# A change to a kernel

A Trainium2 kernel in raw Bass. Each change is traced through the code before it is run; then its result is given, and at the end why.

## The inputs

From the reference program:

~~~python
D_MODEL = 1024
BATCH = 1
SEQ = 512
DEPTH = 2
GRID_W = 64
CTX_LEN = 256
N_MIXERS = 2
HEAD_DIM = 64
N_Q_HEADS = D_MODEL // HEAD_DIM
N_KV_HEADS = N_Q_HEADS // 4
GQA_GROUP = N_Q_HEADS // N_KV_HEADS
Q_DIM = N_Q_HEADS * HEAD_DIM
KV_DIM = N_KV_HEADS * HEAD_DIM
WINDOW = 128
ATTN_BLOCK = 128
ROPE_THETA = 10000.0
ROPE_AXIS_DIM = HEAD_DIM // 2
CONV_WIDTH = 3
D_FF_DENSE = 2816
N_EXPERTS = 8
TOP_K = 2
D_FF_EXPERT = 3584
MOE_BLOCK = 128
LN_EPS = 1e-5
MASK_VALUE = -1e30
DEEPNORM_ALPHA = (2 * DEPTH) ** 0.25
DEEPNORM_BETA = (8 * DEPTH) ** -0.25
N_ATTN_LAYERS = (DEPTH + N_MIXERS - 1) // N_MIXERS
N_CONV_LAYERS = DEPTH // N_MIXERS
N_DENSE_LAYERS = (DEPTH + 1) // 2
N_MOE_LAYERS = DEPTH // 2
kernel_name = 'hybrid_window_gqa_shortconv_moe_dit'
_drawn_inputs = setup_inputs
def setup_inputs(seed: int = 0) -> dict:
    key = jax.random.key(seed)
    ks = jax.random.split(key, 22)
    D = D_MODEL
    def nrm(k, shape, scale):
        return jax.random.normal(k, shape, jnp.float32) * scale
    return {
        'x': nrm(ks[0], (BATCH, SEQ, D), 1.0),
        'c': nrm(ks[1], (BATCH, D), 1.0),
        'ctx': nrm(ks[2], (BATCH, CTX_LEN, D), 1.0),
        'c_ctx': nrm(ks[3], (D,), 1.0),
        'w_mod': nrm(ks[4], (DEPTH, D, 6 * D), 0.5 * D ** -0.5),
        'b_mod': nrm(ks[5], (DEPTH, 6 * D), 0.01),
        'ln_g': 1.0 + nrm(ks[6], (DEPTH, 2, D), 0.02),
        'ln_b': nrm(ks[7], (DEPTH, 2, D), 0.02),
        'attn_w_qkv': nrm(ks[8], (N_ATTN_LAYERS, D, Q_DIM + 2 * KV_DIM), D ** -0.5),
        'attn_w_o': nrm(ks[9], (N_ATTN_LAYERS, Q_DIM, D), Q_DIM ** -0.5 * DEEPNORM_BETA),
        'attn_sink': nrm(ks[10], (N_ATTN_LAYERS, N_Q_HEADS), 0.5),
        'conv_w_in': nrm(ks[11], (N_CONV_LAYERS, D, 3 * D), D ** -0.5),
        'conv_w': nrm(ks[12], (N_CONV_LAYERS, CONV_WIDTH, D), CONV_WIDTH ** -0.5),
        'conv_w_out': nrm(ks[13], (N_CONV_LAYERS, D, D), D ** -0.5 * DEEPNORM_BETA),
        'ffn_w1': nrm(ks[14], (N_DENSE_LAYERS, D, D_FF_DENSE), D ** -0.5),
        'ffn_w3': nrm(ks[15], (N_DENSE_LAYERS, D, D_FF_DENSE), D ** -0.5),
        'ffn_w2': nrm(ks[16], (N_DENSE_LAYERS, D_FF_DENSE, D), D_FF_DENSE ** -0.5 * DEEPNORM_BETA),
        'moe_router': nrm(ks[17], (N_MOE_LAYERS, D, N_EXPERTS), D ** -0.5),
        'moe_w1': nrm(ks[18], (N_MOE_LAYERS, N_EXPERTS, D, D_FF_EXPERT), D ** -0.5),
        'moe_w3': nrm(ks[19], (N_MOE_LAYERS, N_EXPERTS, D, D_FF_EXPERT), D ** -0.5),
        'moe_w2': nrm(ks[20], (N_MOE_LAYERS, N_EXPERTS, D_FF_EXPERT, D), D_FF_EXPERT ** -0.5 * DEEPNORM_BETA),
    }
def setup_inputs(seed=0):
    import zlib
    import numpy as np
    out = dict(_drawn_inputs(seed))
    spreads = {}
    factors = {'ctx': 6.689, 'c_ctx': 3.238, 'b_mod': 6.411, 'attn_sink': 64.0}
    for name, (base, spread) in spreads.items():
        noise = np.random.default_rng([zlib.crc32(name.encode()), seed]).standard_normal(out[name].shape)
        drawn = base * np.exp(spread * noise) if base else spread * noise
        out[name] = __import__('jax').numpy.asarray(drawn.astype(out[name].dtype))
    for name, factor in factors.items():
        out[name] = (out[name] * factor).astype(out[name].dtype)
    return out
~~~

## The kernel

This version passes the check below. Parts that the changes do not touch are left out, as marked.

~~~python
from contextlib import ExitStack, contextmanager
import concourse.bass as bass
from concourse import mybir
F32 = mybir.dt.float32
F32R = mybir.dt.float32r
I32 = mybir.dt.int32
U32 = mybir.dt.uint32
ALU = mybir.AluOpType
ACT = mybir.ActivationFunctionType
AX = mybir.AxisListType
P = 128
D = 1024
KD = D // P
T = 512
CTX = 256
HD = 64
NH = 16
NKV = 4
FF = 2816
NE = 8
FE = 3584
UNIT = 2048
BLK = 128
NBLK = T // BLK
WIN = 3 * BLK
NKEY = CTX + WIN
FF_PARTS = (8, 6, 8)
GROUPS = FE // 512
# ... lines 29 to 34 stand in the diff
SCALE = HD ** -0.5
MASKED = -1e30
DOWN6 = ([0, 1], [2, 3, 4], [5, 6, 7])
NPAIR = NBLK * NH // 2
# ... lines 39 to 50 left out
MOD_A = 8
MOD_E = 12
MOD_B = 4
N_MODB = 7
MOD_AT = {"dn0": 0, "up1": 1, "dn1": 2, "up2": 3, "up2b": 4, "co": 5}
SM = {}
# ... lines 57 to 59 left out
    SM[_n] = (_o, _o + _w)
# ... lines 61 to 63 left out
N_RC = 272
class Turns:
    def __init__(self):
        self.at, self.levels = {}, []
    def n(self, key):
        v = self.at.get(key, 0) + 1
        self.at[key] = v
        for i, per in self.levels:
            if per.get(key):
                v = i * per[key] + v
        return v
    def skip(self, key, k):
        self.at[key] = self.at.get(key, 0) + k
# ... lines 77 to 80 left out
    def loop(self, eng, count, per, start=0):
        before = dict(self.at)
# ... lines 83 to 91 left out
def program(nc, small, xT_in, ctxT_in, rope, maskin, rconst, lnrow, w_mod, w_pre, w_moe, out):
    with ExitStack() as ctx:
        def sem(name):
            return ctx.enter_context(nc.semaphore(name))
        base = 16512
        limit = 229344
        cur = [base]
        def put(name, shape, dt, at=None):
            size = 4
            for s in shape[1:]:
                size *= s
            off = cur[0] if at is None else at
            t = nc.alloc_sbuf_tensor_at(name, shape, dt, offset=off)
            if at is None:
                cur[0] += size
                assert cur[0] <= limit, (name, cur[0])
            else:
# ... lines 109 to 114 stand in the diff
        LO = [put(f"lo{i}", [P, UNIT], F32R) for i in range(3)]
        o_xz = cur[0]
        XZ = put("xz", [P, KD, T], F32)
        o_ah = cur[0]
# ... lines 119 to 125 stand in the diff
        SILC = put("silc", [P, KD, 2], F32)
        IDR = put("idr", [P, P], F32R)
        NRM = put("nrm", [P, NH], F32)
        NM = put("nm", [P, NH], F32)
# ... lines 130 to 134 left out
        cur[0] = (cur[0] + 63) // 64 * 64
        r2 = cur[0]
# ... lines 137 to 174 left out
        XTH = put("xth", [P, KD, CAP], F32R, o_xz)
        XTL = put("xtl", [P, KD, CAP], F32R, o_xz + 8192)
        XR = put("xr", [P, 4, D], F32, r2)
        RAW += [put(f"raw{i}", [P, UNIT], F32, r2 + 16384 + 8192 * (i - 4)) for i in (4, 5)]
        XG = put("xg", [P, 2, D], F32, r2 + 32768)
        HH = put("hh", [P, 2, CAP], F32R, r2 + 40960)
        HL = put("hl", [P, 2, CAP], F32R, r2 + 43008)
        SE = put("se", [P, 2, CAP], F32, r2 + 45056)
        HE = put("he", [P, 2, CAP], F32, r2 + 47104)
# ... lines 184 to 189 left out
        RT = put("rt", [P, N_RC], F32, r2 + 45088)
# ... lines 191 to 207 left out
        OH = put("oh", [P, 2, 4, NE], F32, o + 1504)
        MM = put("mm", [P, 4, NE], F32, o + 1760)
        DD = put("dd", [P, 4, 4], F32, o + 1888)
        PB = put("pb", [P, 4, NE], F32, o + 1952)
        PT1 = put("pt1", [P, 4, NE], F32, o + 2080)
        DF = put("df", [P, 2, 4], F32, o + 2208)
# ... lines 214 to 219 stand in the diff
        GA = put("ga", [P, 2, 4], F32, o + 32)
        RI = put("ri", [P, 16], I32, o + 64)
        assert o + 128 <= limit
        LNR = put("lnr", [P, 2, D], F32, base)
        G2R = put("g2r", [P, D], F32, base + 8192)
        DG = put("dg", [P, KD, P], F32, base + 12288)
        YG = [[put(f"yg{i}{c}", [P, D], F32, base + 16384 + 8192 * i + 4096 * c) for c in range(2)] for i in range(4)]
        ZF = [put(f"zf{i}", [P, D], F32, base + 49152 + 4096 * i) for i in range(4)]
        JUNK = [put(f"junk{i}", [P, D], F32, base + 65536 + 8704 * i) for i in range(2)]
        DGA = put("dga", [P, 8, P], F32, base + 69632)
        ST = put("st", [P, 2, 4], F32, base + 73728)
        STV = put("stv", [P, 4], F32, base + 73760)
        STR = put("str", [P, 4], F32, base + 73792)
# ... lines 233 to 239 stand in the diff
        raw_used = [sem(f"raw_used{i}") for i in range(6)]
        hi_ready = [sem(f"hi_ready{i}") for i in range(6)]
        unit_done = [sem(f"unit_done{i}") for i in range(3)]
        pair_free = [sem(f"pair_free{i}") for i in range(3)]
# ... lines 244 to 261 left out
            "first_half_done", "part_done", "rstd_ready", "shift_ready", "norm_rows", "u_ready", "xn_ready", "t_ready"))
        sg_ready, f_ready, fh_ready, fl_ready = map(sem, ("silu_ready", "f_ready", "fh_ready", "fl_ready"))
        cs_ready, yc_ready = sem("cs_ready"), sem("yc_ready")
        mask_ready, pos_full, gate_in, gate_exp = map(sem, ("choice_ready", "pos_full", "gate_in", "gate_exp"))
# ... lines 266 to 272 stand in the diff
        se_ready, he_ready, hh_ready, hl_ready = map(sem, ("se_ready", "he_ready", "hh_ready", "hl_ready"))
        up_done = [sem("up_first_done"), sem("up_second_done")]
        y_full, ys_a, ys_b, ys_free, y_out = map(sem, ("y_full", "ys_a", "ys_b", "ys_free", "y_out"))
# ... lines 276 to 284 left out
        ident = sm("ident")
        mean_w = sm("mean")
        bmod = sm("bmod").rearrange("p (v t) -> p v t", v=2)
# ... lines 288 to 302 left out
        def ring_per(svs):
            per = {}
            for r in svs:
# ... lines 306 to 312 stand in the diff
                 5: LO5[:].rearrange("p (k n) -> p k n", k=KD)}
        RAW_TURN = {("raw", r): 1 for r in range(6)}
        XT_ORDER = (0, 1, 3, 2)
# ... lines 316 to 354 left out
        def attention_act(act, first_done):
            act.preload_act_table(ACT.Exp)
            for s in range(1, NPAIR + 4):
                p = s - 2
                if 0 <= p < NPAIR:
# ... lines 360 to 362 left out
                    act.activation(PTS[p % 2][:, 0:4, :], turned(0, 4), ACT.Copy).then_inc(pta_ready, 1)
# ... lines 364 to 376 left out
                if q % 2 and q >= 3 and (q - 3) // 2 < NPAIR // 2:
# ... lines 378 to 380 left out
                    act.activation(RROW[t % 2][:], rows_view(), ACT.Copy).then_inc(rrow_ready, 1)
                if s % 2 and s >= 5:
                    t = (s - 5) // 2
                    act.wait_ge(nt_ready, t + 1)
                    act.activation(AH[batch_at(t)], NT[t % 2][:], ACT.Copy).then_inc(oh_ready, 1)
        def attention_dve(dve, tn, late):
# ... lines 387 to 389 left out
            for s in range(NPAIR + 4):
# ... lines 391 to 397 left out
                if s % 2 == 0 and s >= 4 and s // 2 - 2 < NPAIR // 2:
# ... lines 399 to 402 left out
                    dve.tensor_tensor(NT[t % 2][:], out2, RROW[t % 2][:], ALU.mult).then_inc(nt_ready, 1)
# ... lines 404 to 427 left out
        def attention_pe(pe, second_done):
# ... lines 429 to 431 left out
            def scores(s):
# ... lines 433 to 435 left out
                first, last = win[0] * BLK, (win[-1] + 1) * BLK
                def part(f, c, n, keys):
                    rows_ = slice(HD * f, HD * f + HD)
# ... lines 439 to 466 left out
            def row_sums(t):
                pe.wait_ge(rs_ready, t + 1)
                for q in range(2):
                    for f in range(2):
                        h = batch_cols(t).start + 2 * q + f
                        ins = pe.matmul(PSF[HD * f:HD * f + HD, ROWS_AT + q * BLK:ROWS_AT + (q + 1) * BLK],
                                        RS[:, h:h + 1].to_broadcast([P, HD]), ident, start=True, stop=True,
                                        skip_group_check=True, tile_position=(0, HD * f))
# ... lines 475 to 482 left out
            def values(p, chunks):
                b, kp, n = p // 8, p % 8 // 4, n_keys(p)
                for c in chunks:
                    for f in range(2):
# ... lines 487 to 489 left out
                        ins = pe.matmul(PS[HD * f:HD * f + HD, 7, (p % 2) * BLK:(p % 2 + 1) * BLK], v,
                                        PTS[p % 2][:, n * f + c, :], start=(c == 0), stop=(c == n - 1),
                                        skip_group_check=True, tile_position=(0, HD * f))
# ... lines 493 to 531 left out
        def _(sp):
            t = Turns()
            sp.dma_start(SMALL[:], small).then_inc(small_in, 16)
            def load(slot, src):
                sp.wait_ge(raw_used[slot], t.n(("raw", slot)))
                sp.dma_start(RAW[slot][:], src).then_inc(raw_loaded[slot], 16)
# ... lines 538 to 540 left out
            sp.dma_start(CX[:], ctxT_in).then_inc(cxin, 16)
            sp.dma_start(XZ[:], xT_in).then_inc(xin, 16)
            sp.dma_start(MASKF[:], maskin[:, 1, :]).then_inc(mask_in, 16)
            load(1, w_pre[1])
            sp.dma_start(COS[:], rope[:, 0:T]).then_inc(rope_in, 16)
            sp.dma_start(SIN[:], rope[:, T:2 * T]).then_inc(rope_in, 16)
# ... lines 547 to 552 left out
            for name, count, svs in PLAN[2:]:
# ... lines 554 to 559 left out
                else:
                    for j, r in enumerate(svs):
                        load(r, w_pre[u0 + j])
                u0 += count * units
            t.skip(("raw", 3), 1)
            def unit(i):
                return w_moe[bass.ds(i, 1), :, :].rearrange("o p n -> (o p) n") if not isinstance(i, int) else w_moe[i]
# ... lines 567 to 585 stand in the diff
            n_over = sp.value_load(RI[0:1, 11:12], min_val=0, max_val=MAX_OVER)
            with sp.If(n_over > 0):
                with t.loop(sp, n_over, times(RAW_TURN, GROUPS)) as x:
                    e = sp.value_load(RI[0:1, bass.ds(x + 8, 1)], min_val=0, max_val=NE - 1)
                    first_units(e * (6 * GROUPS), (0, 1, 2, 3, 4))
                    with t.loop(sp, GROUPS - 1, RAW_TURN) as g:
                        next_units(e * (6 * GROUPS) + g * 6)
                    load(WHERE[5][0], unit(e * (6 * GROUPS) + (6 * GROUPS - 1)))
            sp.wait_ge(raw_used[WHERE[5][0]], n_over * GROUPS + last_used)
            sp.dma_start(LNR[:], lnrow.rearrange("p (a n) -> p a n", a=2)).then_inc(lnr_in, 16)
            outv = out[0].rearrange("(t p) d -> t p d", p=P)
            for i in range(4):
                sp.wait_ge(out_ready, i + 1)
                sp.dma_start(outv[i], ZF[i][:]).then_inc(out_done, 16)
            sp.wait_ge(out_done, 64)
        @block.gpsimd
        def _(pool):
# ... lines 603 to 605 left out
            with pool.Fori(0, N_ROWS // P) as a:
                pool.dma_start(xg_d[bass.ds(a * P, P), :].rearrange("p (b n) -> p b n", b=2), zeros).then_inc(zeroed, 16)
            with pool.Fori(NE * CAP // P, N_ROWS // P) as a:
                pool.dma_start(yg_d[bass.ds(a * P, P), :].rearrange("p (b n) -> p b n", b=2), zeros).then_inc(zeroed, 16)
            pool.wait_ge(zeroed, ALL_ZEROED)
            pool.wait_ge(ol_ready, 4 * NBLK)
            pool.dma_start(RT[:], rconst).then_inc(rc_in, 16)
# ... lines 613 to 618 left out
            pool.wait_ge(raw_used[3], 1 + 2 + MOD_E // 2)
# ... lines 620 to 622 left out
            for u in range(n_units):
                n, slot = u // MOD_B, u % (2 * MOD_B)
# ... lines 625 to 628 left out
                pool.tensor_tensor(w, w, silc, ALU.mult).then_inc(pool_step, 1)
# ... lines 630 to 634 left out
                pool.tensor_tensor(MSB[:, slot:slot + 1, :], w[:, 0:1, :], w[:, 1:2, :], ALU.add).then_inc(pool_step, 1)
# ... lines 636 to 638 left out
                pool.sem_inc(mod_sums, 1)
            pool.sem_inc(raw_used[3], 1)
            pool.wait_ge(dest_ready, 1)
            for i in range(4):
                pool.wait_ge(ht_ready, i + 1)
                for c in range(2):
                    pool.indirect_dma_start(xg_d[:, :], bass.IndirectOffsetOnAxis(ap=DI[:, c, i:i + 1], axis=0),
                                            HT[:, i, :], None).then_inc(scattered, 16)
            pool.wait_ge(scattered, 16 * 8)
# ... lines 648 to 659 stand in the diff
            with pool.Fori(0, NE - 1) as e:
# ... lines 661 to 678 stand in the diff
            t = Turns()
            def full_split(r, h):
                act.wait_ge(raw_loaded[r], t.n(("raw", r)) * 16)
                act.wait_ge(unit_done[h], t.n(("hs", h)))
                act.activation(HI[h][:], RAW[r][:], ACT.Copy).then_inc(hi_ready[h], 1)
            def done(h):
                act.wait_ge(unit_done[h], t.n(("ud", h)) + 1)
            for s in raw_used:
                act.sem_inc(s, 1)
# ... lines 688 to 693 stand in the diff
            act.sem_inc(ys_a, 1)
            act.wait_ge(small_in, 16)
            act.activation(SILC[:].rearrange("p k v -> p (k v)"), sm("cc"), ACT.Silu)
            act.wait_ge(silp_zero, 1)
            act.activation(SILP[:, :, 0:2], sm("cc").rearrange("p (k v) -> p k v", v=2), ACT.Silu).then_inc(silc_ready, 1)
            act.activation(IDR[:], ident, ACT.Copy).then_inc(idr_ready, 1)
            def mod_row(p):
                act.wait_ge(raw_used[2 * (p % 2) + 1], 2 + p // 2)
                act.activation(MP[p][:], PS[:, p, :], ACT.Copy).then_inc(mrow_ready, 1)
# ... lines 703 to 707 left out
            def mod_part(e):
                act.wait_ge(raw_used[3], 4 + e)
                act.wait_ge(mod_full, 1)
                act.activation(MP[e][:], PS[:, 6, :], ACT.Copy).then_inc(mrow_ready, 1)
# ... lines 712 to 725 left out
            for k in range(KD):
                act.activation(XZ[:, k, :], XZ[:, k, :], ACT.Copy, scale=ALPHA).then_inc(alpha_done, 1)
# ... lines 728 to 730 left out
            act.activation(MASK[:], MASKF[:], ACT.Copy).then_inc(idr_ready, 1)
# ... lines 732 to 737 left out
            def modulated(stage, h, k):
# ... lines 739 to 745 left out
                act.activation(AH[:, k, at], TMP[k % 2][:, at], ACT.Copy).then_inc(ah_ready, 1)
# ... lines 747 to 766 left out
            def high(j):
                r, h = WHERE[j]
                act.wait_ge(raw_loaded[r], t.n(("raw", r)) * 16)
                act.activation(HI_OF[j], raw8(r), ACT.Copy).then_inc(hi_ready[h], 1)
            def gated_tile(b, n, at):
                act.activation(SG[b][:], PS[:, 2 * b, :], ACT.Silu).then_inc(sg_ready, 1)
                act.wait_ge(f_ready, n)
                act.activation(FH[:, at, :].rearrange("p o n -> p (o n)"), TMP[b][:], ACT.Copy).then_inc(fh_ready, 1)
            fl = {"n": 0, "part": 0}
            for name, count, svs in PLAN:
# ... lines 777 to 802 left out
                if name == "conv":
                    def gate_tiles():
                        act.activation(CS[:], PS[:, 0:2, :], ACT.Copy).then_inc(cs_ready, 1)
                    def conv_tiles(i, at):
                        act.wait_ge(yc_ready, i + 1)
                        act.activation(FH[:, at, :], TM2[:], ACT.Copy).then_inc(fh_ready, 1)
# ... lines 809 to 839 left out
                for j, h in enumerate(svs):
# ... lines 841 to 856 left out
                    if name == "kv" and j == 0:
                        act.activation(KC[:].rearrange("p a n -> p (a n)"), PS[:, 2, :], ACT.Copy).then_inc(kv_ready, 1)
                        mod_part(0)
                    if name == "kv" and j == 1:
                        act.activation(VC[:].rearrange("p a n -> p (a n)"), PS[:, 3, :], ACT.Copy).then_inc(kv_ready, 1)
                        act.wait_ge(kv_ready, 2)
                        act.sem_inc(pair_free[1], 1)
                        act.activation(V[:].rearrange("p (b a) n -> p b (a n)", b=2), PS[:, 4:6, :],
                                       ACT.Copy).then_inc(kv_ready, 1)
                        act.wait_ge(kv_ready, 3)
                        act.sem_inc(pair_free[2], 1)
# ... lines 868 to 882 left out
            act.wait_ge(routed, 1)
            act.wait_ge(unit_done[2], t.n(("hs", 2)))
            act.preload_act_table(ACT.Silu)
            def silu(q):
                act.wait_ge(up_done[q], t.n(("up", q)))
# ... lines 888 to 898 stand in the diff
                act.wait_ge(ys_free, r)
                act.activation(YS[:, 0, :].rearrange("p (b n) -> p b n", b=2), PS[:, 4:6, :], ACT.Copy).then_inc(ys_a, 1)
            def group(upto=None):
                silu(0)
                high(0)
                hidden(0)
# ... lines 905 to 917 left out
            def last_group(r):
# ... lines 919 to 922 left out
                hidden(1)
                result(r)
            turn = dict(RAW_TURN)
            turn.update({("up", 0): 1, ("up", 1): 1, "ht": 2})
            turn_e = times(turn, GROUPS)
# ... lines 928 to 933 stand in the diff
                with t.loop(act, GROUPS - 1, turn):
                    group()
                group(e + 1)
            with t.loop(act, GROUPS - 1, turn):
# ... lines 938 to 956 left out
            act.activation(G2R[:].rearrange("p (b n) -> p b n", b=2), PS[:, 0:2, :], ACT.Copy).then_inc(g2_ready, 1)
            for i in range(4):
                act.wait_ge(zf_ready, i + 1)
                act.activation(JUNK[0][:], ZF[i][:], ACT.Copy, scale=1.0 / D, accum_out=ST[:, 0, i:i + 1]).then_inc(st_ready, 1)
                act.activation(JUNK[1][:], ZF[i][:], ACT.Square, scale=D ** -0.5, accum_out=ST[:, 1, i:i + 1]).then_inc(st_ready, 1)
# ... lines 962 to 964 left out
        def _(dve):
            t = Turns()
            def step(ins):
                ins.then_inc(dve_step, 1)
                dve.wait_ge(dve_step, t.n("step"))
            def split(r, h):
                dve.wait_ge(hi_ready[h], t.n(("hs", h)))
                dve.tensor_tensor(LO[h][:], RAW[r][:], HI[h][:].bitcast(F32), ALU.subtract).then_inc(raw_used[r], 1)
# ... lines 973 to 975 left out
            def mod_batch(n):
                first = MOD_A + MOD_E + n * MOD_B
# ... lines 978 to 981 left out
                dve.scalar_tensor_tensor(out=MOD[:, 0, cols_], in0=PS[:, 7, 0:2 * MOD_B], scalar=float(D),
                                         in1=bmod[:, 0, cols_], op0=ALU.mult, op1=ALU.add).then_inc(mod_free, 1)
# ... lines 984 to 990 left out
            dve.tensor_tensor(SEL[:], SEL[:], ident[:, 96:98], ALU.add).then_inc(sel_ready, 1)
            split(0, 0)
            dve.wait_ge(mod_full, t.n("mod"))
            dve.tensor_tensor(MOD[:, :, 0:2 * MOD_A], PS[:, 7, 0:4 * MOD_A].rearrange("p (t v) -> p v t", v=2),
                              bmod[:, :, 0:2 * MOD_A], ALU.add).then_inc(mod_free, 1)
# ... lines 996 to 1001 left out
            for k in range(KD + 1):
                if k < KD:
                    if k >= 2:
                        dve.wait_ge(cxl_ready, k - 1)
                    dve.tensor_scalar(TMP[k % 2][:, 0:CTX], CX[:, k, :], CG[:, k:k + 1], MOD[:, 1, k:k + 1],
                                      ALU.mult, ALU.add).then_inc(ctx_tmp, 1)
                if k >= 1:
                    dve.wait_ge(ctx_tmp, k)
                    dve.wait_ge(cxh_ready, k)
                    dve.tensor_tensor(CXL[:, k - 1, :], TMP[(k - 1) % 2][:, 0:CTX], CXH[:, k - 1, :].bitcast(F32),
                                      ALU.subtract).then_inc(cxl_ready, 1)
            nt = [0]
            def modulate(stage, shift, n_of):
                for k in range(KD):
# ... lines 1016 to 1019 left out
                    dve.tensor_scalar(TMP[k % 2][:], XZ[:, k, :], COEF[:, stage, 0, k:k + 1], shift[:, k:k + 1],
                                      ALU.mult, ALU.add).then_inc(tmp_ready, 1)
# ... lines 1022 to 1178 left out
            for name, count, svs in PLAN:
# ... lines 1180 to 1245 left out
                elif name == "conv":
# ... lines 1247 to 1250 left out
                    def conv_round(i, at, cols_, first):
# ... lines 1252 to 1279 left out
                        dve.tensor_tensor(FL[:, at, :], TM2[:], FH[:, at, :].bitcast(F32),
                                          ALU.subtract).then_inc(fl_ready, 1)
# ... lines 1282 to 1284 left out
                else:
# ... lines 1286 to 1295 left out
                    tiles = DOWN6 if name == "dn1" else [[2 * j, 2 * j + 1] for j in range(4)]
# ... lines 1297 to 1299 left out
                    for j, h in enumerate(svs):
# ... lines 1301 to 1316 left out
                        for k in tiles[j]:
# ... lines 1318 to 1321 left out
                            if lastpart:
# ... lines 1323 to 1325 left out
                                if k % 2:
                                    dve.sem_inc(pair_free[bank // 2], 1)
# ... lines 1328 to 1331 left out
                            else:
                                step(ins)
                                if k % 2:
                                    dve.sem_inc(pair_free[bank // 2], 1)
# ... lines 1336 to 1341 left out
            def by_expert(a):
                return a.rearrange("p (o e) -> p o e", o=1).to_broadcast([P, NBLK, NE])
# ... lines 1344 to 1360 left out
            dve.tensor_tensor(MM[:], OH[:, 0], OH[:, 1], ALU.add).then_inc(mask_ready, 1)
            dve.tensor_tensor(DD[:, 0, :], MX[:, :, 1], MX[:, :, 0], ALU.subtract).then_inc(gate_in, 1)
            def affine_tile(dst, i, first, second):
                src = XR[:, i, :].rearrange("p (b n) -> p b n", b=2)
# ... lines 1365 to 1372 left out
            dve.wait_ge(pos_full, 1)
            step(dve.tensor_copy(RF[:, 0:8], PS[:, 2, 32:40]))
            step(dve.tensor_scalar(OV[:, 0, :], RF[:, 0:8], float(CAP), None, ALU.is_gt))
# ... lines 1376 to 1390 stand in the diff
            step(dve.tensor_copy(RF[:, 11:12], OV[:, 1, 7:8]))
# ... lines 1392 to 1399 stand in the diff
            step(dve.tensor_tensor(GA[:, 1, :], DD[:, 1, :], GA[:, 0, :], ALU.mult))
            dve.wait_ge(spread_full, 4)
            dve.wait_ge(ht_ready, 4)
# ... lines 1403 to 1405 left out
            def gated(q):
                dve.wait_ge(se_ready, t.n("se"))
                dve.tensor_tensor(HE[:], SE[:], up_view(q, 1), ALU.mult).then_inc(he_ready, 1)
            def hidden(q):
                dve.wait_ge(hh_ready, t.n("hh"))
                dve.tensor_tensor(HL[:].rearrange("p a n -> p (a n)"), PS[:, 2 * q, :],
                                  HH[:].rearrange("p a n -> p (a n)").bitcast(F32), ALU.subtract).then_inc(hl_ready, 1)
            def token_tiles(i):
                q = XT_ORDER[i]
                dve.wait_ge(xth_ready, t.n("xth"))
                dve.tensor_tensor(XTL[:, 2 * q:2 * q + 2, :].rearrange("p k n -> p (k n)"), PS[:, q, :],
                                  XTH[:, 2 * q:2 * q + 2, :].rearrange("p k n -> p (k n)").bitcast(F32),
                                  ALU.subtract).then_inc(xtl_ready, 1)
            def result(r):
                dve.wait_ge(y_full, r)
                dve.wait_ge(ys_free, r)
                dve.tensor_copy(YS[:, 1, :].rearrange("p (b n) -> p b n", b=2), PS[:, 6:8, :]).then_inc(ys_b, 1)
# ... lines 1423 to 1451 left out
            dve.sem_inc(ys_b, 1)
# ... lines 1453 to 1515 left out
        def _(pe):
# ... lines 1517 to 1559 left out
            def mod_unit(r, outs):
                pe.wait_ge(raw_loaded[r], t.n(("raw", r)) * 16)
                for k in range(KD):
                    j = 32 * (k % 4)
                    ins = pe.matmul(outs[j:j + 32, :], SILP[:, k, :], raw8(r)[:, k, :], start=(k < 4), stop=(k >= 4),
                                    skip_group_check=True, tile_position=(0, j))
# ... lines 1566 to 1587 left out
            def mod_cols(e):
# ... lines 1589 to 1591 left out
                for c in range(4):
                    at = 4 * e + c
                    ins = pe.matmul(PS[:, 7, at:at + 1], MP[e][:, c * P:(c + 1) * P], SEL[:, 0:1], start=True, stop=True,
                                    skip_group_check=True)
# ... lines 1596 to 1795 left out
            def rows(i):
# ... lines 1797 to 1800 left out
                if i == 2:
                    pe.wait_ge(dest_ready, 1)
# ... lines 1803 to 1806 left out
            def spread(bank, which):
                for k in range(KD):
                    ins = pe.matmul(PS[:, bank + k // 4, (k % 4) * P:(k % 4 + 1) * P],
                                    COEF[:, 3, which, k:k + 1].to_broadcast([P, P]), ident, start=True, stop=True,
                                    skip_group_check=True)
# ... lines 1812 to 1823 left out
            for j in range(4):
                ins = pe.matmul(PS[:, 2, 32:40], ones, MM[:, j, :], start=(j == 0), stop=(j == 3),
                                skip_group_check=True)
# ... lines 1827 to 1833 left out
            pe.wait_ge(routed, 1)
            def arrived(j):
                r, _ = WHERE[j]
                pe.wait_ge(raw_used[r], t.n(("raw", r)) + 1)
            def token_tiles(i):
                q = XT_ORDER[i]
                for k in (2 * q, 2 * q + 1):
                    for s in range(2):
# ... lines 1842 to 1848 stand in the diff
                ks = [k for i in XT_ORDER for k in (2 * i, 2 * i + 1)] if r is not None else list(range(KD))
                for s in range(tiles):
                    cols_ = slice(s * P, (s + 1) * P)
# ... lines 1852 to 1872 stand in the diff
                    for s in range(tiles):
                        cols_ = slice(s * P, (s + 1) * P)
                        for b in range(2):
                            ins = three(PS[:, 4 + 2 * s + b, :], HH[:, k, cols_], HL[:, k, cols_],
                                        hi[:, k, b * 512:(b + 1) * 512], lo[:, k, b * 512:(b + 1) * 512],
                                        first and k == 0, True)
# ... lines 1879 to 1919 stand in the diff
                    pe.wait_ge(xg_in, x * 16 + 16 * (NE + 1))
                    for i in range(4):
                        token_tiles(i)
                    expert(2, x + (NE + 1), False)
            pe.wait_ge(dg_ready, 1)
            for k in range(KD):
                ins = pe.matmul(PS[:, k // 4, (k % 4) * P:(k % 4 + 1) * P], mean_w, DG[:, k, :], start=True, stop=True,
                                skip_group_check=True)
            ins.then_inc(g2_full, 1)
            pe.wait_ge(dga_ready, 1)
            for i in range(4):
# ... lines 1931 to 1933 left out
                for b in range(2):
                    for c in range(2):
                        ins = pe.matmul(PS[:, (2 * i + 2) % 8 + b, :], DGA[:, 2 * i + c, :],
                                        YG[i][c][:, 512 * b:512 * b + 512], start=(c == 0), stop=(c == 1),
                                        skip_group_check=True)
                ins.then_inc(y_mixed, 1)
def kernel(**inputs):
# ... lines 1941 to 1958 left out
    up = np.stack([w1, w3], axis=2).reshape(FF // P, P, UNIT)
# ... lines 1960 to 1970 left out
    for name, count, units in SEGMENTS:
# ... lines 1972 to 1983 left out
    def put(name, v):
        lo, hi = SM[name]
        small[:, lo:hi] = v.reshape(P, hi - lo)
# ... lines 1987 to 2026 left out
~~~

## The check

Each version is built for the chip and then run in the instruction-level simulator with its race detector on. The run must end, and the outputs must be finite and agree with the reference within bounds. A version can fail by a data race, a semaphore race, a deadlock, NaN or inf, wrong values, a read of memory that it has not written, or a refusal by the build. The simulator fills memory that was never written with NaN and refuses most reads of bytes that still belong to an earlier tile.

## Change 1, to the kernel above

~~~diff
--- before.py
+++ after.py
@@ -29,6 +29,10 @@
 CAP = 256
 MAX_OVER = 2 * T // (CAP + 1)
 N_ROWS = (NE + MAX_OVER) * CAP
+PIECE = 32
+PIECE_MAX = 64
+PIECE_ROWS = N_ROWS
+N_PIECED = NE - 1
 ALL_ZEROED = 16 * (N_ROWS + MAX_OVER * CAP) // P
 ALPHA = 4 ** 0.25
 EPS = 1e-5
@@ -109,6 +113,7 @@
                 assert at + size <= limit, (name, at + size)
             return t
         RAW = [put(f"raw{i}", [P, UNIT], F32) for i in range(4)]
+        RAWU = [put(f"raw_up{q}", [P, 2, KD, 256], F32, base + 2 * q * UNIT * 4) for q in range(2)]
         o_hi = cur[0]
         HI = [put(f"hi{i}", [P, UNIT], F32R) for i in range(3)]
         o_lo = cur[0]
@@ -119,7 +124,10 @@
         AH = put("ah", [P, KD, T], F32R)
         o_al = cur[0]
         AL = put("al", [P, KD, T], F32R)
+        o_small = cur[0]
         SMALL = put("small", [P, N_SM], F32)
+        HF = put("hf", [P, 2, PIECE_MAX], F32, o_small + 4 * SM["bmod"][0])
+        assert 2 * PIECE_MAX <= SM["bmod"][1] - SM["bmod"][0]
         MOD = put("mod", [P, 2, 2 * 48], F32)
         COEF = put("coef", [P, 4, 4, KD], F32)
         CG = put("cg", [P, KD], F32)
@@ -214,6 +222,16 @@
         RF = put("rf", [P, 16], F32, o + 2240)
         OV = put("ov", [P, 3, NE], F32, o + 2304)
         ADJ = put("adj", [P, NE], F32, o + 2400)
+        XTF = put("xtf", [P, KD, PIECE_MAX], F32, r2 + 65536)
+        OP = put("op", [P, 2, 4, NE], F32, r2 + 65536)
+        TTF = put("ttf", [P, NE, GROUPS], F32, r2 + 65792)
+        BACK = put("back", [P, 2, 4], U32, o + 2592)
+        PIECE_ADD = put("piece_add", [P, NE], F32, o + 2624)
+        PIECED = put("pieced", [P, NE], F32, o + 2656)
+        INP = put("inp", [P, 4, NE], F32, o + 2688)
+        TT = put("tt", [P, NE * GROUPS], I32, o + 2816)
+        BEFORE = put("before", [P, NE], F32, o + 3040)
+        assert o + 3072 <= r2 + 68608
         YS = put("ys", [P, 2, D], F32, r2 + 68608)
         o = r2 + 68000 // 32 * 32
         DI = put("di", [P, 2, 4], U32, o)
@@ -233,7 +251,7 @@
         SQM = put("sqm", [P, 4], F32, base + 73856)
         PS = ctx.enter_context(nc.psum_tensor("ps", [P, 8, 512], F32))
         xg_d = nc.dram_tensor("dispatched_x", [N_ROWS, D], F32).ap()
-        yg_d = nc.dram_tensor("expert_y", [N_ROWS, D], F32).ap()
+        yg_d = nc.dram_tensor("expert_y", [N_ROWS + NE * PIECE_MAX, D], F32).ap()
         small_in, xin, cxin, rope_in, mask_in, rc_in, lnr_in = map(sem, (
             "small_in", "x_in", "ctx_in", "rope_in", "mask_in", "routing_const_in", "lnrow_in"))
         raw_loaded = [sem(f"raw_loaded{i}") for i in range(6)]
@@ -266,7 +284,8 @@
         wra_ready, wsum_ready, spread_full, ht_ready, xr_ready = map(sem, (
             "router_scaled", "router_sums", "affine_rows_full", "ht_ready", "xr_ready"))
         tr_full, tr_free = sem("rows_full"), sem("rows_free")
-        dest_ready, routed = sem("dest_ready"), sem("routed")
+        dest_ready, routed, back_ready = sem("dest_ready"), sem("routed"), sem("gather_rows_ready")
+        piece_read = [sem(f"piece_read_{n}") for n in ("up_first", "up_second", "down_first", "down_second")]
         zero_ready, zeroed, scattered = sem("zero_ready"), sem("zeroed"), sem("scattered")
         ht_full = sem("ht_full")
         xg_in, xt_full, xth_ready, xtl_ready = map(sem, ("xg_in", "xt_full", "xth_ready", "xtl_ready"))
@@ -306,7 +325,8 @@
                 for key in ("raw", "hs", "ud"):
                     per[(key, r)] = per.get((key, r), 0) + 1
             return per
-        WHERE = {0: (0, 0), 1: (1, 1), 5: (2, 5), 2: (3, 3), 3: (4, 4), 4: (5, 2)}
+        WHERE = {0: (0, 0), 1: (1, 1), 2: (2, 3), 3: (3, 4), 4: (5, 2), 5: (4, 5)}
+        READER = {0: 0, 1: 0, 2: 1, 3: 1, 4: 2, 5: 3}
         HI_OF = {0: HIA[:, 0], 1: HIA[:, 1], 2: HIB[:, 0], 3: HIB[:, 1], 4: HI[2][:].rearrange("p (k n) -> p k n", k=KD),
                  5: HI5[:].rearrange("p (k n) -> p k n", k=KD)}
         LO_OF = {0: LOA[:, 0], 1: LOA[:, 1], 2: LOB[:, 0], 3: LOB[:, 1], 4: LO[2][:].rearrange("p (k n) -> p k n", k=KD),
@@ -567,19 +587,27 @@
             def first_units(at, units):
                 for j in units:
                     load(WHERE[j][0], unit(at + j))
-            def next_units(at):
+            def next_units(at, read=None):
+                def after_piece(j, src):
+                    slot = WHERE[j][0]
+                    sp.wait_ge(raw_used[slot], t.n(("raw", slot)))
+                    if read is not None:
+                        sp.wait_ge(piece_read[READER[j]], read[0] if j == 5 else read[1])
+                    sp.dma_start(RAW[slot][:], src).then_inc(raw_loaded[slot], 16)
                 for j in (0, 1):
-                    load(WHERE[j][0], unit(at + (6 + j)))
-                load(WHERE[5][0], unit(at + 5))
+                    after_piece(j, unit(at + (6 + j)))
+                after_piece(5, unit(at + 5))
                 for j in (2, 3, 4):
-                    load(WHERE[j][0], unit(at + (6 + j)))
-            first_units(0, (0, 1, 2))
+                    after_piece(j, unit(at + (6 + j)))
+            first_units(0, (0, 1, 2, 3))
             sp.wait_ge(stats_full, 5)
-            first_units(0, (3, 4))
+            first_units(0, (4,))
             sp.wait_ge(routed, 1)
             sp.wait_ge(xg_in, 16)
             with t.loop(sp, NE * GROUPS - 1, RAW_TURN) as g:
-                next_units(g * 6)
+                now = sp.value_load(TT[0:1, bass.ds(g, 1)], min_val=1, max_val=NE * GROUPS + 1)
+                then = sp.value_load(TT[0:1, bass.ds(g + 1, 1)], min_val=1, max_val=NE * GROUPS + 1)
+                next_units(g * 6, (now, then))
             load(WHERE[5][0], unit((NE * GROUPS - 1) * 6 + 5))
             last_used = t.n(("raw", WHERE[5][0]))
             t.skip(("raw", WHERE[5][0]), -1)
@@ -648,12 +676,18 @@
             def rows(buf, i):
                 at = slice(i * CAP, (i + 1) * CAP) if isinstance(i, int) else bass.ds(i * CAP, CAP)
                 return buf[at, :].rearrange("(s p) n -> p s n", p=P)
-            def store(i, n):
+            def store(i, n, pieces):
                 pool.wait_ge(ys_a, n + 1)
                 pool.wait_ge(ys_b, n + 1)
                 pool.sem_inc(pool_turn, 1)
                 pool.dma_start(rows(yg_d, i), YS[:]).then_inc(y_out, 16)
-                pool.wait_ge(y_out, n * 16)
+                if pieces:
+                    to = yg_d[bass.ds(i * PIECE_MAX + PIECE_ROWS, PIECE_MAX), :].rearrange("(u t) n -> t u n", t=PIECE)
+                    for c in range(4):
+                        pool.dma_start(to[:, :, c * 256:(c + 1) * 256],
+                                       YS[c * PIECE:(c + 1) * PIECE, 1, 0:512].rearrange("p (u n) -> p u n", u=2)
+                                       ).then_inc(y_out, 16)
+                pool.wait_ge(y_out, n * 80 if pieces else (n + 4 * N_PIECED) * 16)
                 pool.sem_inc(ys_free, 1)
             pool.wait_ge(routed, 1)
             pool.dma_start(XG[:], rows(xg_d, 0)).then_inc(xg_in, 16)
@@ -661,18 +695,19 @@
                 pool.wait_ge(xt_full, e * 4 + 4)
                 pool.sem_inc(pool_turn, 1)
                 pool.dma_start(XG[:], rows(xg_d, e + 1)).then_inc(xg_in, 16)
-                store(e, e + 1)
+                store(e, e + 1, True)
             n_over = pool.value_load(RI[0:1, 11:12], min_val=0, max_val=MAX_OVER)
-            store(NE - 1, NE)
+            store(NE - 1, NE, False)
             with pool.If(n_over > 0):
                 with pool.Fori(0, n_over) as x:
                     pool.dma_start(XG[:], rows(xg_d, x + NE)).then_inc(xg_in, 16)
-                    store(x + NE, x + (NE + 1))
+                    store(x + NE, x + (NE + 1), False)
             pool.sem_inc(y_done, 1)
+            pool.wait_ge(back_ready, 1)
             for i in range(4):
                 for c in range(2):
                     pool.indirect_dma_start(YG[i][c][:, :], None, yg_d[:, :],
-                                            bass.IndirectOffsetOnAxis(ap=DI[:, c, i:i + 1], axis=0)
+                                            bass.IndirectOffsetOnAxis(ap=BACK[:, c, i:i + 1], axis=0)
                                             ).then_inc(yg_in[i], 16)
         @block.scalar
         def _(act):
@@ -688,6 +723,8 @@
             for s in unit_done:
                 act.sem_inc(s, 1)
             for s in pair_free:
+                act.sem_inc(s, 1)
+            for s in piece_read:
                 act.sem_inc(s, 1)
             act.sem_inc(mod_free, 1)
             act.sem_inc(ys_free, 1)
@@ -888,11 +925,15 @@
                 act.activation(SE[:], up_view(q, 0), ACT.Silu).then_inc(se_ready, 1)
             def hidden(q):
                 act.wait_ge(ht_full, t.n("ht"))
-                act.activation(HH[:].rearrange("p a n -> p (a n)"), PS[:, 2 * q, :], ACT.Copy).then_inc(hh_ready, 1)
+                act.activation(HH[:].rearrange("p a n -> p (a n)"), PS[:, 2 * q, :], ACT.Copy)
+                act.activation(HF[:], PS[:, 2 * q, :].rearrange("p (k n) -> p k n", k=2)[:, :, P:P + PIECE_MAX],
+                               ACT.Copy).then_inc(hh_ready, 1)
             def token_tiles(i):
                 q = XT_ORDER[i]
                 act.wait_ge(xt_full, t.n("xt"))
-                act.activation(XTH[:, 2 * q:2 * q + 2, :].rearrange("p k n -> p (k n)"), PS[:, q, :],
+                act.activation(XTH[:, 2 * q:2 * q + 2, :].rearrange("p k n -> p (k n)"), PS[:, q, :], ACT.Copy)
+                act.activation(XTF[:, 2 * q:2 * q + 2, :],
+                               PS[:, q, :].rearrange("p (k n) -> p k n", k=2)[:, :, P:P + PIECE_MAX],
                                ACT.Copy).then_inc(xth_ready, 1)
             def result(r):
                 act.wait_ge(y_full, r)
@@ -928,6 +969,7 @@
             turn_e["xt"] = 4
             for j in (2, 3, 4):
                 high(j)
+            act.wait_ge(back_ready, 1)
             for i in range(4):
                 token_tiles(i)
             with t.loop(act, NE - 1, turn_e) as e:
@@ -1376,15 +1418,16 @@
             step(dve.tensor_tensor_scan(OV[:, 1, :], RT[:, 0:8], OV[:, 0, :], 0.0, ALU.mult, ALU.add))
             step(dve.tensor_scalar(ADJ[:], OV[:, 1, :], float(CAP), float((NE - 2) * CAP), ALU.mult, ALU.add))
             dve.tensor_scalar(PT1[:].rearrange("p t e -> p (t e)"), PS[:, 2, 0:32], float(CAP), None, ALU.is_ge)
+            dve.tensor_scalar(INP[:].rearrange("p t e -> p (t e)"), PS[:, 2, 0:32], float(P), None, ALU.is_ge)
             step(dve.tensor_tensor(ADJ[:], ADJ[:], RT[:, 264:272], ALU.subtract))
             dve.tensor_tensor(PB[:], PS[:, 2, 0:4 * NE].rearrange("p (b e) -> p b e", b=NBLK), by_expert(RT[:, 264:272]),
                               ALU.add)
             step(dve.tensor_tensor(PT1[:], PT1[:], by_expert(ADJ[:]), ALU.mult))
             step(dve.tensor_tensor(PB[:], PB[:], PT1[:], ALU.add))
             for c in range(2):
-                ins = dve.tensor_tensor(OH[:, c], OH[:, c], PB[:], ALU.mult)
+                ins = dve.tensor_tensor(OP[:, c], OH[:, c], PB[:], ALU.mult)
             step(ins)
-            step(dve.tensor_reduce(DF[:], OH[:], AX.X, ALU.add))
+            step(dve.tensor_reduce(DF[:], OP[:], AX.X, ALU.add))
             dve.tensor_copy(DI[:], DF[:]).then_inc(dest_ready, 1)
             for i in range(1, 4):
                 row_tile(i)
@@ -1392,8 +1435,35 @@
             for x in range(MAX_OVER):
                 step(dve.tensor_scalar(OV[:, 2, :], OV[:, 1, :], float(x), None, ALU.is_le))
                 step(dve.tensor_reduce(RF[:, 8 + x:9 + x], OV[:, 2, :], AX.X, ALU.add))
-            step(dve.tensor_copy(RI[:, 0:12], RF[:, 0:12]))
+            counts = RF[:, 0:8]
+            iota = RT[:, 256:264]
+            dve.tensor_scalar(PIECED[:], counts, float(P), None, ALU.is_gt)
+            dve.tensor_scalar(BEFORE[:], counts, float(P + PIECE), None, ALU.is_gt)
+            step(dve.tensor_scalar(PIECE_ADD[:], iota, float(PIECE_MAX - CAP), float(PIECE_ROWS - P), ALU.mult, ALU.add))
+            step(dve.tensor_tensor(BEFORE[:], BEFORE[:], PIECED[:], ALU.add))
+            step(dve.scalar_tensor_tensor(out=PIECED[:], in0=counts, scalar=float(P + PIECE_MAX), in1=PIECED[:],
+                                          op0=ALU.is_le, op1=ALU.mult))
+            step(dve.scalar_tensor_tensor(out=PIECED[:], in0=iota, scalar=float(N_PIECED), in1=PIECED[:],
+                                          op0=ALU.is_lt, op1=ALU.mult))
+            step(dve.scalar_tensor_tensor(out=counts, in0=counts, scalar=float(P + PIECE_MAX), in1=BEFORE[:],
+                                          op0=ALU.is_gt, op1=ALU.add))
+            dve.tensor_copy(RI[:, 0:12], RF[:, 0:12])
+            step(dve.tensor_tensor_scan(BEFORE[:], RT[:, 0:8], PIECED[:], 0.0, ALU.mult, ALU.add))
+            dve.tensor_tensor(TTF[:], PIECED[:].rearrange("p (e o) -> p e o", o=1).to_broadcast([P, NE, GROUPS]),
+                              iota[:, 0:GROUPS].rearrange("p (o g) -> p o g", o=1).to_broadcast([P, NE, GROUPS]), ALU.mult)
+            step(dve.tensor_tensor(BEFORE[:], BEFORE[:], PIECED[:], ALU.subtract))
+            step(dve.tensor_scalar(BEFORE[:], BEFORE[:], float(GROUPS), 1.0, ALU.mult, ALU.add))
+            step(dve.tensor_tensor(TT[:].rearrange("p (e g) -> p e g", e=NE), TTF[:],
+                                   BEFORE[:].rearrange("p (e o) -> p e o", o=1).to_broadcast([P, NE, GROUPS]), ALU.add))
             dve.sem_inc(routed, 1)
+            step(dve.tensor_tensor(PIECE_ADD[:], PIECE_ADD[:], PIECED[:], ALU.mult))
+            step(dve.tensor_tensor(INP[:], INP[:], by_expert(PIECE_ADD[:]), ALU.mult))
+            step(dve.tensor_tensor(PB[:], PB[:], INP[:], ALU.add))
+            for c in range(2):
+                ins = dve.tensor_tensor(OP[:, c], OH[:, c], PB[:], ALU.mult)
+            step(ins)
+            step(dve.tensor_reduce(DF[:], OP[:], AX.X, ALU.add))
+            dve.tensor_copy(BACK[:], DF[:]).then_inc(back_ready, 1)
             dve.wait_ge(gate_exp, 1)
             step(dve.tensor_scalar(DD[:, 2, :], DD[:, 1, :], 1.0, None, ALU.add))
             step(dve.reciprocal(GA[:, 0, :], DD[:, 2, :]))
@@ -1842,7 +1912,17 @@
                         ins = pe.transpose(PS[:, q, (k % 2) * CAP + s * P:(k % 2) * CAP + (s + 1) * P],
                                            XG[:, s, k * P:(k + 1) * P], ident)
                 ins.then_inc(xt_full, 1)
-            def up(q, tiles, r=None, hidden=None):
+            def piece_up(q, pieces):
+                outs = PS[:, 2 * q + 1, :].rearrange("p (a n) -> p a n", a=2)
+                for u in range(pieces):
+                    for k in range(KD):
+                        for j in range(4):
+                            ins = pe.matmul(outs[PIECE * j:PIECE * (j + 1), :, 64 * u:64 * u + 64],
+                                            XTF[:, k, PIECE * u:PIECE * (u + 1)], RAWU[q][:, :, k, 64 * j:64 * j + 64],
+                                            start=(k == 0), stop=(k == KD - 1), skip_group_check=True,
+                                            tile_position=(0, PIECE * j))
+                ins.then_inc(piece_read[q], 1)
+            def up(q, tiles, r=None, hidden=None, pieces=0):
                 for j in (2 * q, 2 * q + 1):
                     arrived(j)
                 hi, lo = ((HIA, LOA), (HIB, LOB))[q]
@@ -1852,21 +1932,42 @@
                     for i, k in enumerate(ks):
                         if r is not None and s == 0 and i % 2 == 0:
                             pe.wait_ge(xtl_ready, r * 4 - (3 - i // 2))
+                        if pieces and i == (0 if r is None else KD - 1):
+                            piece_up(q, pieces)
                         ins = three(PS[:, 2 * q + s, :], XTH[:, k, cols_], XTL[:, k, cols_],
                                     hi[:, :, k, :], lo[:, :, k, :], i == 0, i == KD - 1)
                         if hidden is not None and (s, i) == (0, 2):
-                            turn_hidden(hidden, tiles)
+                            turn_hidden(hidden, tiles, pieces)
                 ins.then_inc(up_done[q], 1)
-            def turn_hidden(q, tiles):
+            def turn_hidden(q, tiles, pieces=0):
                 pe.wait_ge(he_ready, t.n("he"))
                 for k in range(2):
                     for s in range(tiles):
                         ins = pe.transpose(PS[:, 2 * q, k * CAP + s * P:k * CAP + (s + 1) * P],
                                            HE[:, s, k * P:(k + 1) * P], ident)
+                for u in range(pieces):
+                    for h in range(2):
+                        rows_ = slice(64 * h, 64 * h + 64)
+                        ins = pe.matmul(PS[rows_, 2 * q, :].rearrange("p (k n) -> p k n", k=2)[:, :, P + PIECE * u:P + PIECE * (u + 1)],
+                                        HE[:, 1, 64 * u:64 * u + 64],
+                                        ident.rearrange("p (k h n) -> p k h n", k=2, h=2)[:, :, h, :], start=True, stop=True,
+                                        skip_group_check=True, tile_position=(0, 64 * h))
                 ins.then_inc(ht_full, 1)
-            def down(q, tiles, first=False):
+            def piece_down(q, pieces, first):
+                w = RAW[WHERE[4 + q][0]][:].rearrange("p (k n) -> p k n", k=2)
+                for u in range(pieces):
+                    for k in range(2):
+                        for c in range(4):
+                            ins = pe.matmul(PS[PIECE * c:PIECE * (c + 1), 6, 256 * u:256 * u + 256],
+                                            HF[:, k, PIECE * u:PIECE * (u + 1)], w[:, k, 256 * c:256 * c + 256],
+                                            start=(first and k == 0), stop=True, skip_group_check=True,
+                                            tile_position=(0, PIECE * c))
+                ins.then_inc(piece_read[2 + q], 1)
+            def down(q, tiles, first=False, pieces=0):
                 arrived(4 + q)
                 pe.wait_ge(hl_ready, t.n("hl"))
+                if pieces:
+                    piece_down(q, pieces, first)
                 hi = (HI[2], HI5)[q][:].rearrange("p (k n) -> p k n", k=2)
                 lo = (LO[2], LO5)[q][:].rearrange("p (k n) -> p k n", k=2)
                 for k in range(2):
@@ -1879,41 +1980,55 @@
                 return ins
             turn = {("raw", r): 1 for r in range(6)}
             turn.update({"he": 2, "hl": 2})
-            def expert(tiles, r, more):
-                up(0, tiles, r)
-                up(1, tiles, hidden=0)
+            def expert(tiles, r, more, pieces=0):
+                up(0, tiles, r, pieces=pieces)
+                up(1, tiles, hidden=0, pieces=pieces)
                 pe.wait_ge(ys_a, r)
                 pe.wait_ge(ys_b, r)
-                down(0, tiles, True)
-                turn_hidden(1, tiles)
+                down(0, tiles, True, pieces)
+                turn_hidden(1, tiles, pieces)
                 with t.loop(pe, GROUPS - 1, turn):
-                    up(0, tiles)
-                    down(1, tiles)
-                    turn_hidden(0, tiles)
-                    up(1, tiles)
-                    down(0, tiles)
-                    turn_hidden(1, tiles)
+                    up(0, tiles, pieces=pieces)
+                    down(1, tiles, pieces=pieces)
+                    turn_hidden(0, tiles, pieces)
+                    up(1, tiles, pieces=pieces)
+                    down(0, tiles, pieces=pieces)
+                    turn_hidden(1, tiles, pieces)
                 if more:
                     pe.wait_ge(xg_in, r * 16 + 16)
                     for i in range(3):
                         token_tiles(i)
-                down(1, tiles).then_inc(y_full, 1)
+                down(1, tiles, pieces=pieces).then_inc(y_full, 1)
                 if more:
                     token_tiles(3)
-            def either(e, r, more):
-                count = pe.value_load(RI[0:1, bass.ds(e, 1)], min_val=0, max_val=T)
+            def kind_of(e):
+                return pe.value_load(RI[0:1, bass.ds(e, 1)], min_val=0, max_val=3)
+            def pieced(e, r):
+                kind = kind_of(e)
                 saved = dict(t.at)
-                with pe.If(count < P + 1):
-                    expert(1, r, more)
+                with pe.If(kind < 1):
+                    expert(1, r, True)
+                for n in (1, 2):
+                    t.at = dict(saved)
+                    with pe.If(kind == n):
+                        expert(1, r, True, n)
+                t.at = dict(saved)
+                with pe.If(kind > 2):
+                    expert(2, r, True)
+            def whole(e, r):
+                kind = kind_of(e)
+                saved = dict(t.at)
+                with pe.If(kind < 1):
+                    expert(1, r, False)
                 t.at = saved
-                with pe.If(count > P):
-                    expert(2, r, more)
+                with pe.If(kind > 0):
+                    expert(2, r, False)
             pe.wait_ge(xg_in, 16)
             for i in range(4):
                 token_tiles(i)
             with t.loop(pe, NE - 1, times(turn, GROUPS)) as e:
-                either(e, e + 1, True)
-            either(NE - 1, NE, False)
+                pieced(e, e + 1)
+            whole(NE - 1, NE)
             n_over = pe.value_load(RI[0:1, 11:12], min_val=0, max_val=MAX_OVER)
             with pe.If(n_over > 0):
                 with t.loop(pe, n_over, times(turn, GROUPS)) as x:
~~~

### Trace

1. Hunks in order.
- Constants: `PIECE` 32, `PIECE_MAX` 64, `PIECE_ROWS` = N_ROWS, `N_PIECED` 7.
- `RAWU[q]`: views over raw0..raw3. `HF`: view over the bmod part of SMALL.
- `XTF` and `OP` at r2+65536, `TTF` at r2+65792; `BACK` to `BEFORE` at o+2592..o+3072; `yg_d` grows by 512 rows.
- Semaphores `back_ready` and four `piece_read`. `WHERE` is remapped, and `READER` added.
- SP: `next_units` waits on `piece_read` with values from `TT`; slots 0 to 3 load early.
- Pool: `store` gains four piece DMAs; the gather uses `BACK`.
- ACT: `HF` and `XTF` copies, a `back_ready` wait.
- DVE: `OP` replaces in-place `OH`; kinds, `TT`, `BACK`.
- PE: `piece_up`, `piece_down`, a piece transpose, a four-way branch.

2. Do `RAWU` views match the slots? RAW is the first `put` at `base`, 8192 bytes each, so `RAWU[0]` is raw0+raw1 and `RAWU[1]` is raw2+raw3. Units 0 to 3 now sit in slots 0 to 3. PE reads them after `arrived(j)`, which waits on the DVE split that followed the load.

3. Are the reload waits right? `TT[e,g] = PIECED*g + BEFORE*7 + 1`, with BEFORE an exclusive count. With expert 0 pieced, TT is 1,2,3. Trip g=0 loads group 1 of units 0 to 4 with `then`=2: the initial 1 plus one `piece_read`. Unit 5 of group 0 waits `now`=1, because its earlier occupant was group -1. Trip 54 reads TT[54] and TT[55], inside 56 entries. Expert 7 is never pieced, so the trailing load needs no wait. Slot 4: 55 loop loads, the load after it waits for 56, and `last_used` is 57, with 56 releases and the initial one. These close.

4. Pool counts: stores 1 to 7 issue 5 DMAs each, and `n * 80` matches. The eighth waits (8+28)*16 = 576 = 560+16. Piece row: e*256+pos + e*(64-256) + N_ROWS-128 = N_ROWS+64e+(pos-128), and the DMA writes row N_ROWS+i*64+u*32+t. They agree.

5. Piece transpose: output row m, column (k,n) is HE row k*64+h*32+n, column 64u+m. That row belongs to j=2k+h, so its hidden index is 64j+m = 128k+64h+m, which is row 64h+m of chunk k. Correct. `HF` is rewritten only after the next `ht_full`, which follows `piece_down` on PE; the Trainium skill's TensorE page says matmuls complete in program order. Closed.

6. Which bytes does `XTF` cover? `XTF` is 8*64*4 = 2048 bytes, r2+65536..r2+67584. `o` is set in a left-out line, but the printed lines pin it. DI, GA and RI hold r2+68000..r2+68128 (r2 is rounded to 64). The new block starts at o+2592, and `assert o + 3072 <= r2 + 68608` gives o <= r2+65536. With o = r2+65536, ADJ ends at r2+67968 just under DI, BACK starts at r2+68128 exactly where RI ends, and BEFORE ends exactly at YS. A lower o, down to r2+62465, would lay BACK..BEFORE over XTF or DI/RI, or straddle XTF; a far lower one cannot be excluded from the printed lines, but the gap 2432..2592 has no other evident reason. So o = r2+65536 is taken.

7. Then `XTF` covers o..o+2048: OH (1504..1760), MM, DD (o+1888..o+1952) and most of PB. Who still uses them when ACT writes? ACT's first write follows `act.wait_ge(back_ready, 1)`. DVE increments `back_ready` on `dve.tensor_copy(BACK[:], DF[:])`, after its last reads of OH, PB and OP in queue order. OH, PB and OP close there.

8. DD does not. After `back_ready` DVE still runs:
`dve.wait_ge(gate_exp, 1)`
`step(dve.tensor_scalar(DD[:, 2, :], DD[:, 1, :], 1.0, ...))`
then the reciprocal of `DD[:, 2, :]`, then `DD[:, 1, :] * GA[:, 0, :]`. These read and write o+1888..o+1952.
ACT's token tiles go q = 0,1,3,2. The third writes `XTF[:, 6:8, :]`, that is o+1536..o+2048, which contains all of DD (k=7, elements 24 to 39).

9. Does anything order the third tile after the gate arithmetic? ACT waits `back_ready` (before those DVE instructions) and `xt_full`. PE's `xt_full` follows `pe.wait_ge(routed, 1)` and `xg_in`; Pool's XG load follows `routed`. `routed` is earlier still. `high(j)` waits on `raw_loaded` only, and those loads wait on `raw_used` and `stats_full`. `token_tiles` on PE has no DVE wait; `xtl_ready` is first awaited later, in `up`. `gate_exp` runs from ACT to DVE, the wrong way. So no printed line orders the DD accesses and the XTF write, although the XG load makes the DVE work likely to finish earlier in time. The old code had no XTF, so it never met this. Unless a left-out line orders them, this is a data race.

10. A second place: `piece_down` with `pieces=2`. Loop order is u, then k, then c, with `start=(first and k == 0)`. For u=0, quadrant c writes bank 6 columns 0..255 and accumulates k=1. Then u=1, k=0 starts again on the same bank and quadrant. The PSUM page says a starting matmul clears the bits of the whole 2 KiB bank on that quadrant, so u=0's bits are cleared while its data stay. The next `piece_down`, with `first` False, finds u=0 bits clear and overwrites: the first 256 of 3584 hidden columns are lost for those 32 tokens. This needs an expert below 7 with 161 to 192 rows; mean load is 128, so it is plausible but depends on the draw.

11. `piece_up` also restarts for u=1, but u=0's sum is complete by then and nothing accumulates onto it later. Bank 2q+1 is free: the last `he_ready` wait, or in the first `up` all four `xtl_ready`, precedes it. `HF` for kind 0 copies PSUM columns that `HH` already copied. Whether bmod is dead by then is in left-out code.

12. Weighing: unless a left-out line orders it, the DD/XTF conflict exists on every schedule and for every input, before any output is compared, though it also rests on the inferred value of `o`. The bank-wide clear gives finite wrong values only for some counts and is met later. The forecast is a data race between ACT's `XTF` write and DVE's gate arithmetic on `DD`, with wrong values as the runner-up.

Verdict before the run: it fails with a data race (chance of passing: 14 in 100).

### Result

The version read memory that it had not written, or went out of bounds.

~~~text
RuntimeError: Attempt to read data for sbuf tensor raw_up0_53 (id: 10) accessed memory that's potentially conflicting with
  - raw0_49 (line 108, 
~~~

## Trying a fix

The message refuses a read through `raw_up0_53`, which is `RAWU[0]`, because its bytes overlap `raw0_49`; line 108 is given for raw0, and there the text is cut. The added `RAWU` line makes a second tensor over raw0 and raw1, but SP's DMAs and the earlier loads write those bytes through `RAW[slot]`. The first `raw_up0` reader printed is PE's `piece_up`, so even correctly timed data is read under a name that never wrote it. One tensor must own each pair, with both the slots and the pair as views of it; that keeps the matmuls two units wide, and `RAWU[1]` is mended likewise. Two suspected faults named in steps 8 to 10 are also covered: `back_ready` is moved after the gate arithmetic on `DD`, and `piece_down` must clear the bank only at u = 0.

~~~diff
--- before.py
+++ after.py
@@ -113,6 +113,7 @@
                 assert at + size <= limit, (name, at + size)
             return t
-        RAW = [put(f"raw{i}", [P, UNIT], F32) for i in range(4)]
-        RAWU = [put(f"raw_up{q}", [P, 2, KD, 256], F32, base + 2 * q * UNIT * 4) for q in range(2)]
+        RAWP = [put(f"raw_pair{q}", [P, 2, UNIT], F32) for q in range(2)]
+        RAW = [RAWP[i // 2][:, i % 2, :] for i in range(4)]
+        RAWU = [pair[:].rearrange("p a (k n) -> p a k n", k=KD) for pair in RAWP]
         o_hi = cur[0]
         HI = [put(f"hi{i}", [P, UNIT], F32R) for i in range(3)]
@@ -1464,9 +1465,10 @@
             step(ins)
             step(dve.tensor_reduce(DF[:], OP[:], AX.X, ALU.add))
-            dve.tensor_copy(BACK[:], DF[:]).then_inc(back_ready, 1)
+            step(dve.tensor_copy(BACK[:], DF[:]))
             dve.wait_ge(gate_exp, 1)
             step(dve.tensor_scalar(DD[:, 2, :], DD[:, 1, :], 1.0, None, ALU.add))
             step(dve.reciprocal(GA[:, 0, :], DD[:, 2, :]))
             step(dve.tensor_tensor(GA[:, 1, :], DD[:, 1, :], GA[:, 0, :], ALU.mult))
+            dve.sem_inc(back_ready, 1)
             dve.wait_ge(spread_full, 4)
             dve.wait_ge(ht_ready, 4)
@@ -1961,5 +1963,5 @@
                             ins = pe.matmul(PS[PIECE * c:PIECE * (c + 1), 6, 256 * u:256 * u + 256],
                                             HF[:, k, PIECE * u:PIECE * (u + 1)], w[:, k, 256 * c:256 * c + 256],
-                                            start=(first and k == 0), stop=True, skip_group_check=True,
+                                            start=(first and u == 0 and k == 0), stop=True, skip_group_check=True,
                                             tile_position=(0, PIECE * c))
                 ins.then_inc(piece_read[2 + q], 1)
~~~

Writes and reads of slots 0 to 3 now share one tensor per pair at unchanged addresses and total size. The later `back_ready` holds ACT until `DD` is dead; no cycle arises if ACT's gate exponential precedes its wait, which is likely. New risks are left-out lines that need `RAW` entries to be tensors rather than views, and aliases the first message hid: `HF` over bmod, `XTF` over routing tables, the earlier load of slot 2. Passing is somewhat more likely than not. Chance of passing: 66 in 100.

The patched version passed the check.

The pass confirms that single ownership of each pair cures the refusal. The same loads and reads remain in place at the same addresses, so for this read the patch only quiets the check. No run tested the other two hunks alone, so no run proves either of the two "faults". Moving `back_ready` is perhaps more order than needed; "until `DD` is dead" assumes that left-out lines never use `DD` later. The patched version was not run on a chip.

## Why change 1 failed

The rule, from the message and the stated check, is that most reads, `piece_up`'s matmul read here included, must go through the tensor that owns the bytes; an equal address under another name does not count for them. Before the change PE had no `piece_up`, and the printed loads and splits used `RAW` on both sides.

On a chip the old version would read the intended bytes. The SBUF page says an operand is a start address with steps and counts, and `arrived(j)` puts the read after the load. For this fault only the checker objects (not run on a chip).

The trace in hindsight. Step 2 went wrong. It asked "Do `RAWU` views match the slots?" and closed on the offset and on `arrived(j)`. It and step 1 called `RAWU` a view (step 1 `HF` too), but `put` runs `nc.alloc_sbuf_tensor_at(name, ...)`, so each is a separate tensor. Searching the printed code for a writer of `RAWU` finds none, which shows the refusal beforehand. `HF` and `XTF` differ: ACT writes them under their own names before PE reads them.

Steps 8 and 9 named a race on `DD` against `XTF`, and step 12 put it on every schedule. Step 12's forecast of a data race was wrong: the run ended in the refused read. No printed run reports that race, and the conflict rests on an inferred `o`. The patched version moves `back_ready`, so its pass does not settle whether the race was there.

Step 10's bank-wide clear in `piece_down` follows from the PSUM page, and the patched version starts only at u = 0. No printed run shows that an expert took `pieces=2`, so the pass does not show that this hunk was exercised.

To carry over. When a change lays a second named tensor over existing SBUF bytes, check that each read under one name follows a write of those bytes under that same name, with no write under the other name in between; where that does not hold, write and read those bytes through one tensor, for example with both as views of it, since matching addresses and correct waits do not satisfy this checker.
